# A change to a kernel

A Trainium2 kernel in Tile. Each change is traced through the code before it is run; then its result is given, and at the end why.

## The inputs

From the reference program:

~~~python
D_MODEL = 2048
BATCH = 1
SEQ = 256
DEPTH = 2
GRID_W = 64
CTX_LEN = 256
EXPAND = 2
D_INNER = EXPAND * D_MODEL
A_WIDTH = D_INNER // 2
H_A = 8
DV_A = A_WIDTH // H_A
DK_A = DV_A // 2
QK_WIDTH = H_A * DK_A
B_WIDTH = D_INNER - A_WIDTH
G_B = 8
GB_DIM = B_WIDTH // G_B
EVEN_IN = 2 * QK_WIDTH + 2 * A_WIDTH + 2 * B_WIDTH
C_WIDTH = D_INNER
ODD_IN = 4 * C_WIDTH
CONV_W = 3
CHUNK = 128
ROPE_BASE = 10000.0
EPS = 1e-6
N_EVEN = (DEPTH + 1) // 2
N_ODD = DEPTH // 2
kernel_name = "hybrid_retnet_fnet_shortconv_prefix_dit"
_drawn_inputs = setup_inputs
def setup_inputs(seed: int = 0) -> dict:
    key = jax.random.key(seed)
    ks = jax.random.split(key, 15)
    def nrm(k, shape, scale):
        return jax.random.normal(k, shape, jnp.float32) * scale
    base = jnp.asarray(np.log(-np.log1p(-2.0 ** (-5.0 - np.arange(H_A)))), jnp.float32)
    return {
        'x': nrm(ks[0], (BATCH, SEQ, D_MODEL), 1.0),
        'c': nrm(ks[1], (BATCH, D_MODEL), 1.0),
        'ctx': nrm(ks[2], (BATCH, CTX_LEN, D_MODEL), 1.0),
        'c_ctx': nrm(ks[3], (D_MODEL,), 1.0),
        'ada_w': nrm(ks[4], (DEPTH, D_MODEL, 3 * D_MODEL), 0.5 * D_MODEL ** -0.5),
        'ada_b': nrm(ks[5], (DEPTH, 3 * D_MODEL), 0.02),
        'norm_w': 1.0 + nrm(ks[6], (DEPTH, D_MODEL), 0.02),
        'ev_w_in': nrm(ks[7], (N_EVEN, D_MODEL, EVEN_IN), D_MODEL ** -0.5),
        'ret_decay_logit': base[None, None, :] + nrm(ks[8], (N_EVEN, 2, H_A), 0.1),
        'fno_w': nrm(ks[9], (N_EVEN, G_B, GB_DIM, GB_DIM), GB_DIM ** -0.5),
        'ev_w_out': nrm(ks[10], (N_EVEN, D_INNER, D_MODEL), D_INNER ** -0.5),
        'od_w_in': nrm(ks[11], (N_ODD, D_MODEL, ODD_IN), D_MODEL ** -0.5),
        'conv_w': nrm(ks[12], (N_ODD, CONV_W, C_WIDTH), CONV_W ** -0.5),
        'od_w_out': nrm(ks[13], (N_ODD, C_WIDTH, D_MODEL), C_WIDTH ** -0.5),
        'final_norm_w': 1.0 + nrm(ks[14], (D_MODEL,), 0.02),
    }
def setup_inputs(seed=0):
    import zlib
    import numpy as np
    out = dict(_drawn_inputs(seed))
    spreads = {}
    factors = {'norm_w': 4.967, 'final_norm_w': 2.785}
    for name, (base, spread) in spreads.items():
        noise = np.random.default_rng([zlib.crc32(name.encode()), seed]).standard_normal(out[name].shape)
        drawn = base * np.exp(spread * noise) if base else spread * noise
        out[name] = __import__('jax').numpy.asarray(drawn.astype(out[name].dtype))
    for name, factor in factors.items():
        out[name] = (out[name] * factor).astype(out[name].dtype)
    return out
~~~

## The kernel

This version passes the check below. Parts that the changes do not touch are left out, as marked.

~~~python
from contextlib import ExitStack
import numpy as np
import concourse.bass as bass
from concourse import mybir
F32 = mybir.dt.float32
F32R = mybir.dt.float32r
AF = mybir.ActivationFunctionType
ALU = mybir.AluOpType
AX = mybir.AxisListType
D = 2048
T = 256
H = 8
DK = 128
P = 128
EPS = 1e-6
C_C, C_CC, C_AB0, C_NW0, C_ABG, C_NW1, C_FNW, C_LOG, C_CV = 0, 16, 32, 64, 80, 144, 160, 176, 192
N_COLS = 288
K_D, K_CK, K_SK, K_CQ, K_SQ, K_SEL = 0, 512, 768, 1024, 1280, 1536
N_CST = 1538
def body(tc, a, out):
    nc = tc.nc
    es = ExitStack()
    with es:
# ... lines 24 to 32 stand in the diff
            nc.tensor.matmul(o, l, r, start=start, stop=stop, skip_group_check=True)
        def sub(o, x, hi):
            nc.vector.tensor_tensor(o, x, hi.bitcast(F32), op=ALU.subtract)
        def mul(o, x, y):
            nc.vector.tensor_tensor(o, x, y, op=ALU.mult)
# ... lines 38 to 44 stand in the diff
        nc.vector.memset(eps[:], EPS)
        gv = const.tile([P, 64], F32, name="gv")
        mods = const.tile([P, 64], F32, name="mods")
        lg = const.tile([P, 48], F32, name="lg")
        sc32 = const.tile([P, 16, 32], F32, name="sc32")
        def load_raw(src):
            raw = wp.tile([P, 2048], F32, tag="raw", name="raw")
            nc.sync.dma_start(raw[:], src)
            return raw
        def split_w(raw):
            parts = []
            for hf in range(2):
                sl = raw[:, hf * 1024:(hf + 1) * 1024]
                hi = wp.tile([P, 1024], F32R, tag="whi", name="whi")
                lo = wp.tile([P, 1024], F32R, tag="wlo", name="wlo")
                nc.scalar.copy(hi[:], sl)
# ... lines 61 to 70 stand in the diff
                raw = load_raw(wd[i0 + kt])
                bg()
                for hf, (hi, lo) in enumerate(split_w(raw)):
                    for k4 in range(4):
                        kc = kt * 8 + hf * 4 + k4
                        fst, lst = kc == 0, kc == nkt * 8 - 1
                        for t, st in zip(ps, streams):
                            x = st[kc // 2]
                            for m in range(2):
# ... lines 80 to 85 stand in the diff
            for kt in range(4):
                raw = load_raw(wd[i0 + kt])
                bg()
                for hf, (hi, lo) in enumerate(split_w(raw)):
                    for k2 in range(2):
                        kc = kt * 4 + hf * 2 + k2
                        fst, lst = kc == 0, kc == 15
                        wh, wl = hi[:, k2 * 512:k2 * 512 + 512], lo[:, k2 * 512:k2 * 512 + 512]
                        for t, st in zip(ps, streams):
                            x = st[kc // 2]
                            for m in range(2):
                                xh = x[:, kc % 2, m * 128:m * 128 + 128]
                                xl = x[:, kc % 2, 256 + m * 128:256 + m * 128 + 128]
# ... lines 99 to 104 stand in the diff
            nc.scalar.copy(r[:], t[:, :, 256:512])
            s = pool.tile([P, 2, 256], F32, tag=name, bufs=bufs, name=name)
            add(s[:], t[:, :, 0:256], r[:])
            return s
        def rstd_bc(pool, ps_sum, n):
            r = pool.tile([P, 256], F32, tag="rstd", bufs=2, name="rstd")
            nc.scalar.activation(r[:], ps_sum, AF.Sqrt, bias=eps[:], scale=1.0 / n)
            nc.vector.reciprocal(r[:], r[:])
            return r
        def modulate(pool, dst, x, col, shift, rs):
            t = pool.tile([P, 256], F32, tag="modt", bufs=3, name="modt")
            nc.vector.scalar_tensor_tensor(t[:], x, col, rs[:], op0=ALU.mult, op1=ALU.mult)
            nc.scalar.activation(dst[:, 0:256], t[:], AF.Identity, bias=shift)
            nc.vector.scalar_tensor_tensor(dst[:, 256:512], t[:], shift, dst[:, 0:256].bitcast(F32),
                                           op0=ALU.add, op1=ALU.subtract)
        def split_act(dst, y):
            nc.scalar.copy(dst[:, :, 0:256], y)
            sub(dst[:, :, 256:512], y, dst[:, :, 0:256])
        hx = [act_tile(f"hx{e}", f"hx{e}") for e in range(8)]
        hc = [act_tile(f"c{e}", f"hc{e}") for e in range(8)]
# ... lines 125 to 202 stand in the diff
                raw = load_raw(a["adaT"][j])
                nc.vector.tensor_tensor_reduce(out=raw[:], in0=raw[:], in1=scb[:], scale=1.0, scalar=0.0,
                                               op0=ALU.mult, op1=ALU.add, accum_out=gv[:, j:j + 1])
            return f
        tasks.extend(mk_task(j) for j in range(64))
        nc.scalar.activation(lg[:, 0:16], cols[:, C_LOG:C_LOG + 16], AF.Exp)
        nc.vector.tensor_scalar(lg[:, 16:32], lg[:, 0:16], 256.0 * -1.0, None, op0=ALU.mult)
        nc.vector.tensor_scalar(lg[:, 32:48], lg[:, 0:16], -1.0, None, op0=ALU.mult)
        tabD = cst[:, K_D:K_D + 512]
        def masks(h):
            m = rp.tile([P, 4, 256], F32, tag="m4", bufs=2, name="mask")
            t1 = rp.tile([P, 512], F32, tag="t2", bufs=5, name="mt")
            t2 = rp.tile([P, 512], F32, tag="t2", bufs=5, name="mt")
            mx = m[:, 0:2, :].rearrange("p a b -> p (a b)")
            mc = m[:, 2:4, :].rearrange("p a b -> p (a b)")
            nc.vector.tensor_scalar(t1[:], tabD, 0.0, lg[:, 32 + h:33 + h], op0=ALU.max, op1=ALU.mult)
            nc.vector.tensor_scalar(t2[:], tabD, 0.0, lg[:, 8 + h:9 + h], op0=ALU.min, op1=ALU.mult)
            add(t1[:], t1[:], t2[:])
            nc.scalar.activation(mx, t1[:], AF.Exp)
            nc.scalar.activation(t2[:], tabD, AF.Exp, scale=lg[:, 32 + h:33 + h], bias=lg[:, 16 + h:17 + h])
            nc.scalar.activation(mc, tabD, AF.Exp, scale=lg[:, 8 + h:9 + h], bias=lg[:, 24 + h:25 + h])
            add(mc, mc, t2[:])
            return m
        def rope(t, tag, cc, ss):
            sw = rp.tile([P, 2, 256], F32, tag="t2", bufs=5, name="sw")
            nc.scalar.copy(sw[0:64, :, :], t[64:128, :, :])
            nc.scalar.copy(sw[64:128, :, :], t[0:64, :, :])
            o = rp.tile([P, 2, 256], F32, tag=tag, bufs=1, name=tag)
            mul(o[:], t, cst[:, cc:cc + 256].unsqueeze(1).to_broadcast([P, 2, 256]))
# ... lines 232 to 264 stand in the diff
            nc.scalar.activation(g[:], s[:], AF.Silu)
            return g
        w0 = a["w0"]
# ... lines 268 to 296 stand in the diff
            for hh in range(2):
# ... lines 298 to 365 stand in the diff
                            c0 = cs * 256 + d * 128
                            zh_, zl_ = zh[:, c, c0:c0 + 128], zl[:, c, c0:c0 + 128]
                            ph_, pl_ = ph[:, c, cs * 256:cs * 256 + 256], pl[:, c, cs * 256:cs * 256 + 256]
                            mm(o, zh_, ph_, n == 0, False)
# ... lines 370 to 379 stand in the diff
        add(mods[:], gv[:], cols[:, C_ABG:C_ABG + 64])
        nc.vector.scalar_tensor_tensor(mods[:, 16:32], mods[:, 16:32], 1.0, cols[:, C_NW1:C_NW1 + 16],
                                       op0=ALU.add, op1=ALU.mult)
        l1 = es.enter_context(tc.tile_pool(name="l1", bufs=1))
        x1 = [l1.tile([P, 2, 256], F32, name=f"x1_{b}") for b in range(8)]
        def residual(t, b, gcol, xin, dst, acc):
            s = lr(l1, t)
            sq = l1.tile([P, 2, 256], F32, tag="t2", bufs=5, name="sq")
            for m in range(2):
                nc.vector.scalar_tensor_tensor(dst[:, m, :], s[:, m, :], mods[:, gcol + 2 * b + m:gcol + 2 * b + m + 1],
                                               xin[:, m, :], op0=ALU.mult, op1=ALU.add)
            if b == 0:
                nc.scalar.square(acc[:], dst[:])
            else:
                nc.scalar.square(sq[:], dst[:])
                add(acc[:], acc[:], sq[:])
        def total(acc):
            ps = psum("tot")
            mm(ps[:, 0, 0:256], ones[:], acc[:, 0, :], True, False)
# ... lines 399 to 410 stand in the diff
            modulate(l1, h1[kc // 2][:, kc % 2, :], x1[kc // 2][:, kc % 2, :], mods[:, 16 + kc:17 + kc],
                     mods[:, 32 + kc:33 + kc], rs1)
        w1 = a["w1"]
        y1 = []
        for b in range(16):
            tcg, = group_t(w1, b * 8, 2, [h1])
            scg = lr(l1, tcg, "scg", 2)
            txt, = group_t(w1, b * 8 + 2, 2, [h1])
            z = lr(l1, txt, "z", 2)
            mul(z[:], z[:], scg[:])
            cv = l1.tile([P, 2, 256], F32, tag="cv", bufs=2, name="cv")
            for m in range(2):
                w = [cols[:, C_CV + j * 32 + 2 * b + m:C_CV + j * 32 + 2 * b + m + 1] for j in range(3)]
                z4 = z[:, m, :].rearrange("p (r w) -> p r w", w=64)
                c4 = cv[:, m, :].rearrange("p (r w) -> p r w", w=64)
                nc.vector.tensor_scalar(cv[:, m, :], z[:, m, :], w[1], None, op0=ALU.mult)
                nc.vector.scalar_tensor_tensor(c4[:, :, 1:64], z4[:, :, 0:63], w[0], c4[:, :, 1:64],
                                               op0=ALU.mult, op1=ALU.add)
                nc.vector.scalar_tensor_tensor(c4[:, :, 0:63], z4[:, :, 1:64], w[2], c4[:, :, 0:63],
                                               op0=ALU.mult, op1=ALU.add)
            tbg, = group_t(w1, b * 8 + 4, 2, [h1])
            sbg = lr(l1, tbg)
            mul(cv[:], cv[:], sbg[:])
            tg, = group_t(w1, b * 8 + 6, 2, [h1])
            sg = silu_lr(l1, tg, "t2", 5)
            mul(cv[:], cv[:], sg[:])
            y1.append(act_tile(f"a{b}" if b < 8 else f"c{b - 8}", f"y1_{b}"))
            split_act(y1[b], cv[:])
        acc1 = l1.tile([P, 2, 256], F32, tag="acc", name="acc1")
        for b in range(8):
            t, = group_t(a["w1o"], 4 * b, 4, [y1])
            residual(t, b, 48, x1[b], x1[b], acc1)
        rs2 = total(acc1)
        for b in range(8):
            o = l1.tile([P, 2, 256], F32, tag="t2", bufs=5, name="fo")
            for m in range(2):
                nc.vector.scalar_tensor_tensor(o[:, m, :], x1[b][:, m, :], cols[:, C_FNW + 2 * b + m:C_FNW + 2 * b + m + 1],
                                               rs2[:], op0=ALU.mult, op1=ALU.mult)
            nc.sync.dma_start(out[:, 2 * b:2 * b + 2, :], o[:])
def _tile_t(w):
    k = w.shape[0] // 1024
    return w.reshape(k, 8, P, 256).transpose(0, 2, 1, 3).reshape(k, P, 2048)
def _tile_n(w):
    return w.reshape(4, 4, P, 512).transpose(0, 2, 1, 3).reshape(4, P, 2048)
def _col(v):
    return v.reshape(-1, P).T
def _layout(i):
    f = {n: np.asarray(v) for n, v in i.items()}
    ada, w0, w1 = f["ada_w"], f["ev_w_in"][0], f["od_w_in"][0]
    ab = f["ada_b"]
    a = {}
    a["xT"] = f["x"][0].T.reshape(16, P, T).transpose(1, 0, 2)
    a["ctxT"] = f["ctx"][0].T.reshape(16, P, T).transpose(1, 0, 2)
    conv = np.concatenate([_col(f["conv_w"][0, j]) for j in range(3)], axis=1)
    a["cols"] = np.concatenate([
        _col(f["c"][0]), _col(f["c_ctx"]), _col(ab[0, D:2 * D]), _col(ab[0, 0:D]), _col(f["norm_w"][0]),
        _col(ab[0, 2 * D:]), _col(ab[1, D:2 * D]), _col(ab[1, 0:D]), _col(ab[1, 2 * D:]),
        _col(f["norm_w"][1]), _col(f["final_norm_w"]),
        np.broadcast_to(f["ret_decay_logit"][0].reshape(1, 16), (P, 16)), conv], axis=1)
    a["cb"] = np.broadcast_to(f["c"][0][None, :], (P, D))
    s = np.stack([ada[0][:, D:2 * D], ada[0][:, 0:D]])
    s = s.reshape(2, 4, 4, P, 8, 256).transpose(4, 1, 3, 2, 0, 5)
    a["ada0"] = s.reshape(32, P, 2048)
    g = np.concatenate([ada[0][:, 2 * D:].T, ada[1][:, D:2 * D].T, ada[1][:, 0:D].T, ada[1][:, 2 * D:].T])
    a["adaT"] = g.reshape(64, P, D)
    qo, ko, vo, gao, uo, gbo = 0, 1024, 2048, 4096, 6144, 8192
    st = np.concatenate([w0[:, ko:ko + 256], w0[:, qo:qo + 256], w0[:, vo:vo + 512]], axis=1)
    a["w0s"] = st.reshape(8, 2, P, 1024).transpose(0, 2, 1, 3).reshape(8, P, 2048)
    ts = []
    for pr in range(4):
        if pr:
            ts.append(_tile_t(w0[:, ko + 256 * pr:ko + 256 * pr + 256]))
            ts.append(_tile_t(w0[:, qo + 256 * pr:qo + 256 * pr + 256]))
            ts.append(_tile_n(w0[:, vo + 512 * pr:vo + 512 * pr + 512]))
        for hh in range(2):
            o = gao + 512 * pr + 256 * hh
            ts.append(_tile_t(w0[:, o:o + 256]))
    for gp in range(4):
        ts.append(_tile_n(w0[:, uo + 512 * gp:uo + 512 * gp + 512]))
        for gg in range(2):
            o = gbo + 512 * gp + 256 * gg
            ts.append(_tile_t(w0[:, o:o + 256]))
    a["w0"] = np.concatenate(ts)
    a["w0o"] = np.concatenate([_tile_t(f["ev_w_out"][0][:, 256 * b:256 * b + 256]) for b in range(8)])
    ts = []
    for b in range(16):
        for part in (1, 2, 0, 3):
            ts.append(_tile_t(w1[:, part * 4096 + 256 * b:part * 4096 + 256 * b + 256]))
    a["w1"] = np.concatenate(ts)
    a["w1o"] = np.concatenate([_tile_t(f["od_w_out"][0][:, 256 * b:256 * b + 256]) for b in range(8)])
    a["fno"] = f["fno_w"][0].reshape(8, 2, P, 256).transpose(0, 2, 1, 3)
# ... lines 502 to 507 left out
    cs, sn = np.cos(ang).T.astype(np.float32), np.sin(ang).T.astype(np.float32)
    ck = np.concatenate([cs, cs])
# ... lines 510 to 514 left out
    a["cst"] = np.concatenate([dd.transpose(1, 0, 2).reshape(P, 512), ck, sk, ck * ks, sk * ks, sel], axis=1)
    l = np.arange(256)
    th = 2 * np.pi * ((l[:, None] * l[None, :]) % 256) / 256
    dft = np.concatenate([np.cos(th) / 16, np.sin(th) / 16], axis=1).astype(np.float32)
    a["dft"] = dft.reshape(2, P, 512).transpose(1, 0, 2)
    return {n: np.ascontiguousarray(v, dtype=np.float32) for n, v in a.items()}
def kernel(**inputs):
# ... lines 522 to 532 left out
    return np.ascontiguousarray(o.transpose(1, 0, 2).reshape(D, T).T)[None]
~~~

## The check

Each version is built for the chip and then run in the instruction-level simulator with its race detector on. The run must end, and the outputs must be finite and agree with the reference within bounds. A version can fail by a data race, a semaphore race, a deadlock, NaN or inf, wrong values, a read of memory that it has not written, or a refusal by the build. The simulator fills memory that was never written with NaN and refuses most reads of bytes that still belong to an earlier tile. Tile gives a tile its slot at its first write; tiles of one tag take their slots in the order in which the code first writes them, while other ready work may be reordered; a deadlock over slots is found when the kernel is built.

## Change 1, to the kernel above

~~~diff
--- before.py
+++ after.py
@@ -24,9 +24,12 @@
         const = es.enter_context(tc.tile_pool(name="const", bufs=1))
         acts = es.enter_context(tc.tile_pool(name="acts", bufs=1))
         wp = es.enter_context(tc.tile_pool(name="wp", bufs=3))
-        pp = es.enter_context(tc.tile_pool(name="pp", bufs=4, space=bass.MemoryType.PSUM))
+        pp = es.enter_context(tc.tile_pool(name="pp", bufs=3, space=bass.MemoryType.PSUM))
+        ap = es.enter_context(tc.tile_pool(name="ap", bufs=2, space=bass.MemoryType.PSUM))
         def psum(name):
             return pp.tile([P, 2, 512], F32, tag="ps", name=name)
+        def bank(name):
+            return ap.tile([P, 512], F32, tag="bk", name=name)
         def act_tile(tag, name):
             return acts.tile([P, 2, 512], F32R, tag=tag, name=name)
         def mm(o, l, r, start, stop):
@@ -38,7 +41,7 @@
         def add(o, x, y):
             nc.vector.tensor_tensor(o, x, y, op=ALU.add)
         cols = const.tile([P, N_COLS], F32, name="cols")
-        nc.scalar.dma_start(cols[:], a["cols"])
+        nc.sync.dma_start(cols[:], a["cols"])
         ones = const.tile([P, P], F32, name="ones")
         nc.vector.memset(ones[:], 1.0)
         eps = const.tile([P, 1], F32, name="eps")
@@ -61,10 +64,15 @@
                 sub(lo[:], sl, hi[:])
                 parts.append((hi, lo))
             return parts
-        tasks = []
+        tasks, stages = [], []
         def bg():
             if tasks:
                 tasks.pop(0)()
+        def hook():
+            if stages:
+                f = stages.pop(0)
+                if f is not None:
+                    f()
         def group_t(wd, i0, nkt, streams):
             ps = [psum("gT") for _ in streams]
             for kt in range(nkt):
@@ -80,6 +88,7 @@
                                 c0 = k4 * 256 + m * 128
                                 mm(t[:, m, :], hi[:, c0:c0 + 128], x[:, kc % 2, :], fst, False)
                                 mm(t[:, m, 0:256], lo[:, c0:c0 + 128], x[:, kc % 2, 0:256], False, lst)
+                    hook()
             return ps
         def group_n(wd, i0, streams):
             ps = [psum("gN") for _ in streams]
@@ -99,6 +108,7 @@
                                 mm(t[:, m, :], xh, wh, fst, False)
                                 mm(t[:, m, :], xl, wh, False, False)
                                 mm(t[:, m, :], xh, wl, False, lst)
+                    hook()
             return ps
         def lr(pool, t, name="t2", bufs=5):
             r = pool.tile([P, 2, 256], F32, tag="t2", bufs=5, name="lr_r")
@@ -125,78 +135,114 @@
         r_es = ExitStack()
         rp = r_es.enter_context(tc.tile_pool(name="ret", bufs=1))
         cst = rp.tile([P, N_CST], F32, name="cst")
+        nc.sync.dma_start(cst[:], a["cst"])
         xT = [acts.tile([P, 4, 256], F32, tag=f"a{q}", name=f"xT{q}") for q in range(4)]
         cT = [acts.tile([P, 4, 256], F32, tag=f"a{4 + q}", name=f"cT{q}") for q in range(4)]
-        for q in range(4):
-            nc.scalar.dma_start(xT[q][:], a["xT"][:, q * 4:q * 4 + 4, :])
-        for q in range(4):
-            nc.scalar.dma_start(cT[q][:], a["ctxT"][:, q * 4:q * 4 + 4, :])
-        nc.scalar.dma_start(cst[:], a["cst"])
+        def load_x(tiles, src):
+            for q in range(4):
+                nc.sync.dma_start(tiles[q][:], src[:, q * 4:q * 4 + 4, :])
+        def load_ada(e):
+            return [load_raw(a["ada0"][e * 4 + kq]) for kq in range(4)]
+        def norm_sums(tiles, rs):
+            ps = bank("stat")
+            for q in range(4):
+                sq = rp.tile([P, 4, 256], F32, tag="m4", bufs=2, name="sq4")
+                nc.scalar.square(sq[:], tiles[q][:])
+                for k in range(4):
+                    mm(ps[:, 0:256], ones[:], sq[:, k, :], q == 0 and k == 0, q == 3 and k == 3)
+            nc.scalar.activation(rs[:], ps[:, 0:256], AF.Sqrt, bias=eps[:], scale=1.0 / D)
+            nc.vector.reciprocal(rs[:], rs[:])
         scol = const.tile([P, 32], F32, name="scol")
         nc.scalar.activation(scol[:], cols[:, C_C:C_C + 32], AF.Silu)
         nc.vector.tensor_copy(sc32[:, :, 0:16], scol[:, 0:16].unsqueeze(2).to_broadcast([P, 16, 16]))
         nc.vector.tensor_copy(sc32[:, :, 16:32], scol[:, 16:32].unsqueeze(2).to_broadcast([P, 16, 16]))
         nc.vector.tensor_scalar(cols[:, C_AB0:C_AB0 + 16], cols[:, C_AB0:C_AB0 + 16], 1.0, None, op0=ALU.add)
-        stat = psum("stat")
         rs_x = rp.tile([P, 256], F32, tag="rstd", bufs=2, name="rs_x")
         rs_c = rp.tile([P, 256], F32, tag="rstd", bufs=2, name="rs_c")
-        for s, (src, rs) in enumerate(((xT, rs_x), (cT, rs_c))):
-            for q in range(4):
-                sq = rp.tile([P, 4, 256], F32, tag="m4", bufs=2, name="sq4")
-                nc.scalar.square(sq[:], src[q][:])
-                for k in range(4):
-                    mm(stat[:, s, 0:256], ones[:], sq[:, k, :], q == 0 and k == 0, q == 3 and k == 3)
-            nc.scalar.activation(rs[:], stat[:, s, 0:256], AF.Sqrt, bias=eps[:], scale=1.0 / D)
-            nc.vector.reciprocal(rs[:], rs[:])
-        pk = psum("pk")
-        pq = psum("pq")
-        pvx = psum("pvx")
-        pvc = None
-        for e in range(8):
-            for kq in range(4):
-                raw = load_raw(a["ada0"][e * 4 + kq])
-                for t in range(4):
-                    mm(pq[32 * t:32 * t + 32, 1, :], sc32[:, kq * 4 + t, :], raw[:, t * 512:t * 512 + 512],
-                       kq == 0, kq == 3)
+        load_x(xT, a["xT"])
+        norm_sums(xT, rs_x)
+        pk, pvx, pvc = psum("pk"), psum("pvx"), psum("pvc")
+        gp, pq = bank("gemv"), bank("pq")
+        def gemv(raw, kq):
+            for t in range(4):
+                mm(gp[32 * t:32 * t + 32, :], sc32[:, kq * 4 + t, :], raw[:, t * 512:t * 512 + 512], kq == 0, kq == 3)
+        def gather():
             gs = rp.tile([P, 512], F32, tag="t2", bufs=5, name="gs")
-            nc.vector.tensor_copy(gs[:], pq[:, 1, :])
+            nc.vector.tensor_copy(gs[:], gp[:])
+            return gs
+        def modulation(e, gs):
             for n in range(4):
-                mm(pq[:, 1, 2 * n:2 * n + 2], gs[:, n * 128:n * 128 + 128], cst[:, K_SEL:K_SEL + 2], True, True)
+                mm(gp[:, 2 * n:2 * n + 2], gs[:, n * 128:n * 128 + 128], cst[:, K_SEL:K_SEL + 2], True, True)
             md = rp.tile([P, 4, 2], F32, tag="md", bufs=2, name="md")
-            add(md[:, 0:2, :], pq[:, 1, 0:4].rearrange("p (n s) -> p n s", s=2),
+            add(md[:, 0:2, :], gp[:, 0:4].rearrange("p (n s) -> p n s", s=2),
                 cols[:, C_AB0 + 2 * e:C_AB0 + 2 * e + 2].unsqueeze(2).to_broadcast([P, 2, 2]))
-            add(md[:, 2:4, :], pq[:, 1, 4:8].rearrange("p (n s) -> p n s", s=2),
+            add(md[:, 2:4, :], gp[:, 4:8].rearrange("p (n s) -> p n s", s=2),
                 cols[:, C_AB0 + 16 + 2 * e:C_AB0 + 18 + 2 * e].unsqueeze(2).to_broadcast([P, 2, 2]))
             mul(md[:, 0:2, :], md[:, 0:2, :],
                 cols[:, C_NW0 + 2 * e:C_NW0 + 2 * e + 2].unsqueeze(2).to_broadcast([P, 2, 2]))
-            raw = load_raw(a["w0s"][e])
-            if pvc is None:
-                pvc = psum("pvc")
-            for k2, (hi, lo) in enumerate(split_w(raw)):
+            return md
+        def mod_stream(e, md, s):
+            dst, src, rs = ((hx, xT, rs_x), (hc, cT, rs_c))[s]
+            for k2 in range(2):
                 kc = 2 * e + k2
-                fst, lst = kc == 0, kc == 15
-                for s, (dst, src, rs) in enumerate(((hx, xT, rs_x), (hc, cT, rs_c))):
-                    modulate(rp, dst[e][:, k2, :], src[kc // 4][:, kc % 4, :], md[:, k2, s:s + 1],
-                             md[:, 2 + k2, s:s + 1], rs)
-                for s, st in enumerate((hx, hc)):
-                    xh, xl = st[e][:, k2, 0:256], st[e][:, k2, 256:512]
-                    blocks = [(0, pk, s, 0), (128, pk, s, 1)]
-                    if s == 0:
-                        blocks += [(256, pq, 0, 0), (384, pq, 0, 1)]
-                    for c0, t, b, m in blocks:
-                        o = t[:, b, m * 256:m * 256 + 256]
-                        mm(o, hi[:, c0:c0 + 128], xh, fst and m == 0, False)
-                        mm(o, hi[:, c0:c0 + 128], xl, False, False)
-                        mm(o, lo[:, c0:c0 + 128], xh, False, lst)
-                    t = (pvx, pvc)[s]
-                    for m in range(2):
-                        xh = st[e][:, k2, m * 128:m * 128 + 128]
-                        xl = st[e][:, k2, 256 + m * 128:256 + m * 128 + 128]
-                        mm(t[:, m, :], xh, hi[:, 512:1024], fst, False)
-                        mm(t[:, m, :], xl, hi[:, 512:1024], False, False)
-                        mm(t[:, m, :], xh, lo[:, 512:1024], False, lst)
+                modulate(rp, dst[e][:, k2, :], src[kc // 4][:, kc % 4, :], md[:, k2, s:s + 1],
+                         md[:, 2 + k2, s:s + 1], rs)
+        def main_k(e, w, s, blocks):
+            for k2, (hi, lo) in enumerate(w):
+                kc = 2 * e + k2
+                x = (hx, hc)[s][e]
+                xh, xl = x[:, k2, 0:256], x[:, k2, 256:512]
+                for c0, t, m in blocks:
+                    o = t[:, m * 256:m * 256 + 256]
+                    mm(o, hi[:, c0:c0 + 128], xh, kc == 0 and m == 0, False)
+                    mm(o, hi[:, c0:c0 + 128], xl, False, False)
+                    mm(o, lo[:, c0:c0 + 128], xh, False, kc == 15)
+        def main_v(e, w, s):
+            t = (pvx, pvc)[s]
+            for k2, (hi, lo) in enumerate(w):
+                kc = 2 * e + k2
+                x = (hx, hc)[s][e]
+                for m in range(2):
+                    xh, xl = x[:, k2, m * 128:m * 128 + 128], x[:, k2, 256 + m * 128:256 + m * 128 + 128]
+                    mm(t[:, m, :], xh, hi[:, 512:1024], kc == 0, False)
+                    mm(t[:, m, :], xl, hi[:, 512:1024], False, False)
+                    mm(t[:, m, :], xh, lo[:, 512:1024], False, kc == 15)
+        kq_x = [(0, pk[:, 0, :], 0), (128, pk[:, 0, :], 1), (256, pq, 0), (384, pq, 1)]
+        k_c = [(0, pk[:, 1, :], 0), (128, pk[:, 1, :], 1)]
+        raws = load_ada(0)
+        for kq in range(4):
+            gemv(raws[kq], kq)
+        gs = gather()
+        md = modulation(0, gs)
+        mod_stream(0, md, 0)
+        w = split_w(load_raw(a["w0s"][0]))
+        load_x(cT, a["ctxT"])
+        for e in range(8):
+            more = e < 7
+            if e:
+                mod_stream(e, md, 1)
+            raws = load_ada(e + 1) if more else None
+            main_k(e, w, 0, kq_x)
+            if more:
+                gemv(raws[0], 0)
+            main_v(e, w, 0)
+            if e == 0:
+                norm_sums(cT, rs_c)
+                mod_stream(0, md, 1)
+            if more:
+                for kq in range(1, 4):
+                    gemv(raws[kq], kq)
+                gs = gather()
+                wn = split_w(load_raw(a["w0s"][e + 1]))
+            main_k(e, w, 1, k_c)
+            if more:
+                md = modulation(e + 1, gs)
+                mod_stream(e + 1, md, 0)
+            main_v(e, w, 1)
+            if more:
+                w = wn
         scb = const.tile([P, 2048], F32, name="scb")
-        nc.scalar.dma_start(scb[:], a["cb"])
+        nc.sync.dma_start(scb[:], a["cb"])
         nc.scalar.activation(scb[:], scb[:], AF.Silu)
         def mk_task(j):
             def f():
@@ -232,33 +278,32 @@
             mul(sw[:], sw[:], cst[:, ss:ss + 256].unsqueeze(1).to_broadcast([P, 2, 256]))
             add(o[:], o[:], sw[:])
             return o
-        def retention(pr, q, k, kc, v, sga, yA):
-            for hh in range(2):
-                h = 2 * pr + hh
-                m = masks(h)
-                S = psum("S")
-                for jc in range(4):
-                    src = k if jc < 2 else kc
-                    mm(S[:, jc // 2, (jc % 2) * 256:(jc % 2) * 256 + 256],
-                       src[:, hh, (jc % 2) * 128:(jc % 2) * 128 + 128], q[:, hh, :], True, True)
-                sm = rp.tile([P, 4, 256], F32, tag="m4", bufs=2, name="sm")
-                mul(sm[:].rearrange("p a b -> p (a b)"), S[:].rearrange("p a b -> p (a b)"),
-                    m[:].rearrange("p a b -> p (a b)"))
-                o = psum("o")
+        def retention(hh, m, q, k, kc, v):
+            got = {}
+            def scores():
+                for j2, src in enumerate((k, kc)):
+                    S = bank("S")
+                    for jc in range(2):
+                        mm(S[:, jc * 256:jc * 256 + 256], src[:, hh, jc * 128:jc * 128 + 128], q[:, hh, :], True, True)
+                    mx = m[:, 2 * j2:2 * j2 + 2, :].rearrange("p a b -> p (a b)")
+                    mul(mx, S[:], mx)
+            def values():
+                o = got["o"] = bank("o")
+                vv = v()
                 for e in range(2):
                     for jc in range(4):
-                        mm(o[:, 0, e * 256:e * 256 + 256], v[:, jc, hh * 256 + e * 128:hh * 256 + e * 128 + 128],
-                           sm[:, jc, :], jc == 0, jc == 3)
-                o2 = o[:, 0, :].rearrange("p (e t) -> p e t", e=2)
-                sq = rp.tile([P, 2, 256], F32, tag="t2", bufs=5, name="sq")
-                nc.scalar.square(sq[:], o2)
+                        mm(o[:, e * 256:e * 256 + 256], vv[:, jc, hh * 256 + e * 128:hh * 256 + e * 128 + 128],
+                           m[:, jc, :], jc == 0, jc == 3)
+                sq = got["sq"] = rp.tile([P, 2, 256], F32, tag="t2", bufs=5, name="sq")
+                nc.scalar.square(sq[:], o[:].rearrange("p (e t) -> p e t", e=2))
                 add(sq[:, 0, :], sq[:, 0, :], sq[:, 1, :])
-                mm(o[:, 1, 0:256], ones[:], sq[:, 0, :], True, True)
-                rs = rstd_bc(rp, o[:, 1, 0:256], 256)
-                t = rp.tile([P, 2, 256], F32, tag="t2", bufs=5, name="ot")
-                mul(t[:], o2, rs[:].unsqueeze(1).to_broadcast([P, 2, 256]))
-                mul(t[:], t[:], sga[hh][:])
-                split_act(yA[h], t[:])
+            def norm():
+                ps = bank("ss")
+                mm(ps[:, 0:256], ones[:], got["sq"][:, 0, :], True, True)
+                rs = rstd_bc(rp, ps[:, 0:256], 256)
+                t = got["t"] = rp.tile([P, 2, 256], F32, tag="ot", bufs=2, name="ot")
+                mul(t[:], got["o"][:].rearrange("p (e t) -> p e t", e=2), rs[:].unsqueeze(1).to_broadcast([P, 2, 256]))
+            return scores, values, norm, got
         def silu_lr(pool, t, tag, nb=2):
             s = lr(pool, t)
             g = pool.tile([P, 2, 256], F32, tag=tag, bufs=nb, name=tag)
@@ -268,29 +313,32 @@
         iw = 0
         yA = [None] * 8
         for pr in range(4):
+            mk = [masks(2 * pr), masks(2 * pr + 1)]
+            vbox = []
             if pr == 0:
-                pk_x = pk[:, 0, :].rearrange("p (m t) -> p m t", m=2)
-                pk_c = pk[:, 1, :].rearrange("p (m t) -> p m t", m=2)
-                pq_x = pq[:, 0, :].rearrange("p (m t) -> p m t", m=2)
                 kc = rp.tile([P, 2, 256], F32, tag="kc", bufs=1, name="kc")
-                nc.scalar.copy(kc[:], pk_c)
-                k = rope(pk_x, "k", K_CK, K_SK)
-                q = rope(pq_x, "q", K_CQ, K_SQ)
-                pv = [pvx, pvc]
+                nc.scalar.copy(kc[:], pk[:, 1, :].rearrange("p (m t) -> p m t", m=2))
+                k = rope(pk[:, 0, :].rearrange("p (m t) -> p m t", m=2), "k", K_CK, K_SK)
+                q = rope(pq[:].rearrange("p (m t) -> p m t", m=2), "q", K_CQ, K_SQ)
             else:
                 tk, tkc = group_t(w0, iw, 2, [hx, hc])
                 iw += 2
                 k = rope(lr(rp, tk)[:], "k", K_CK, K_SK)
-                r = rp.tile([P, 2, 256], F32, tag="t2", bufs=5, name="lr_r")
-                nc.scalar.copy(r[:], tkc[:, :, 256:512])
-                kc = rp.tile([P, 2, 256], F32, tag="kc", bufs=1, name="kc")
-                add(kc[:], tkc[:, :, 0:256], r[:])
+                kc = lr(rp, tkc, "kc", 1)
                 tq, = group_t(w0, iw, 2, [hx])
                 iw += 2
                 q = rope(lr(rp, tq)[:], "q", K_CQ, K_SQ)
+            h0, h1 = [retention(hh, mk[hh], q, k, kc, lambda: vbox[0]) for hh in range(2)]
+            if pr == 0:
+                pv = [pvx, pvc]
+                stages += [None, h0[0], h1[0], h0[1], h0[2], h1[1], None, h1[2]]
+            else:
+                stages += [None, h0[0], None, h1[0], None, None, None, None]
+                stages += [None, h0[1], None, h0[2], None, h1[1], None, h1[2]]
                 pv = group_n(w0, iw, [hx, hc])
                 iw += 4
             v = rp.tile([P, 4, 512], F32, tag="v", bufs=1, name="v")
+            vbox.append(v)
             nc.scalar.copy(v[:, 0:2, :], pv[0][:])
             nc.scalar.copy(v[:, 2:4, :], pv[1][:])
             sga = []
@@ -298,68 +346,65 @@
                 tg, = group_t(w0, iw, 2, [hx])
                 iw += 2
                 sga.append(silu_lr(rp, tg, "sga"))
-            for hh in range(2):
-                yA[2 * pr + hh] = act_tile(f"a{2 * pr + hh}", f"yA{2 * pr + hh}")
-            retention(pr, q, k, kc, v, sga, yA)
+            for hh, hd in enumerate((h0, h1)):
+                y = yA[2 * pr + hh] = act_tile(f"a{2 * pr + hh}", f"yA{2 * pr + hh}")
+                t = hd[3]["t"]
+                mul(t[:], t[:], sga[hh][:])
+                split_act(y, t[:])
         r_es.close()
         f_es = ExitStack()
         fp = f_es.enter_context(tc.tile_pool(name="fou", bufs=1))
         tr = fp.tile([P, 2, 512], F32, tag="ul", name="tr")
-        nc.scalar.dma_start(tr[:], a["dft"])
+        nc.sync.dma_start(tr[:], a["dft"])
         th = fp.tile([P, 2, 512], F32R, name="th")
         tl = fp.tile([P, 2, 512], F32R, name="tl")
         nc.scalar.copy(th[:], tr[:])
         sub(tl[:], tr[:], th[:])
-        yB = [None] * 8
-        for gp in range(4):
-            pu, = group_n(w0, iw, [hx])
-            iw += 4
-            uh = fp.tile([P, 2, 512], F32R, tag="uh", name="uh")
-            ul = fp.tile([P, 2, 512], F32R, tag="ul", name="ul")
-            nc.scalar.copy(uh[:], pu[:])
-            sub(ul[:], pu[:], uh[:])
-            for gg in range(2):
-                g = 2 * gp + gg
-                tg, = group_t(w0, iw, 2, [hx])
-                iw += 2
-                sgb = silu_lr(fp, tg, "sgb", 1)
-                wr = fp.tile([P, 2, 256], F32, tag="t2", bufs=5, name="wr")
-                nc.scalar.dma_start(wr[:], a["fno"][g])
+        ys = yA + [None] * 8
+        def fourier(g):
+            got = {}
+            def tables():
                 wgh = fp.tile([P, 2, 256], F32R, tag="wgh", name="wgh")
                 wgl = fp.tile([P, 2, 256], F32R, tag="wgl", name="wgl")
+                wr = got["wr"]
                 nc.scalar.copy(wgh[:], wr[:])
                 sub(wgl[:], wr[:], wgh[:])
-                pz = psum("pz")
+                zh = fp.tile([P, 2, 512], F32R, tag="zh", name="zh")
+                zl = fp.tile([P, 2, 512], F32R, tag="zl", name="zl")
                 for c in range(2):
+                    pz = bank("pz")
                     for cs in range(2):
-                        o = pz[:, c, cs * 256:cs * 256 + 256]
+                        o = pz[:, cs * 256:cs * 256 + 256]
                         for c2 in range(2):
                             c0 = cs * 256 + c * 128
                             mm(o, th[:, c2, c0:c0 + 128], wgh[:, c2, :], c2 == 0, False)
                             mm(o, tl[:, c2, c0:c0 + 128], wgh[:, c2, :], False, False)
                             mm(o, th[:, c2, c0:c0 + 128], wgl[:, c2, :], False, c2 == 1)
-                zh = fp.tile([P, 2, 512], F32R, tag="zh", name="zh")
-                zl = fp.tile([P, 2, 512], F32R, tag="zl", name="zl")
-                nc.scalar.copy(zh[:, :, 0:256], pz[:, :, 0:256])
-                sub(zl[:, :, 0:256], pz[:, :, 0:256], zh[:, :, 0:256])
-                nc.scalar.activation(zh[:, :, 256:512], pz[:, :, 256:512], AF.Copy, scale=-1.0)
-                nc.vector.scalar_tensor_tensor(zl[:, :, 256:512], pz[:, :, 256:512], -1.0,
-                                               zh[:, :, 256:512].bitcast(F32), op0=ALU.mult, op1=ALU.subtract)
-                pP = psum("pP")
-                for ch in range(2):
-                    c0 = gg * 256 + ch * 128
-                    for lc in range(2):
-                        o = pP[:, ch, :]
-                        mm(o, uh[:, lc, c0:c0 + 128], th[:, lc, :], lc == 0, False)
-                        mm(o, ul[:, lc, c0:c0 + 128], th[:, lc, :], False, False)
-                        mm(o, uh[:, lc, c0:c0 + 128], tl[:, lc, :], False, lc == 1)
+                    nc.scalar.copy(zh[:, c, 0:256], pz[:, 0:256])
+                    sub(zl[:, c, 0:256], pz[:, 0:256], zh[:, c, 0:256])
+                    nc.scalar.activation(zh[:, c, 256:512], pz[:, 256:512], AF.Copy, scale=-1.0)
+                    nc.vector.scalar_tensor_tensor(zl[:, c, 256:512], pz[:, 256:512], -1.0,
+                                                   zh[:, c, 256:512].bitcast(F32), op0=ALU.mult, op1=ALU.subtract)
+                got["z"] = zh, zl
+            def tokens():
+                uh, ul = ubox[-1]
                 ph = fp.tile([P, 2, 512], F32R, tag="ph", name="ph")
                 pl = fp.tile([P, 2, 512], F32R, tag="pl", name="pl")
-                nc.scalar.copy(ph[:], pP[:])
-                sub(pl[:], pP[:], ph[:])
-                py = psum("py")
+                for ch in range(2):
+                    pP = bank("pP")
+                    c0 = (g % 2) * 256 + ch * 128
+                    for lc in range(2):
+                        mm(pP[:], uh[:, lc, c0:c0 + 128], th[:, lc, :], lc == 0, False)
+                        mm(pP[:], ul[:, lc, c0:c0 + 128], th[:, lc, :], False, False)
+                        mm(pP[:], uh[:, lc, c0:c0 + 128], tl[:, lc, :], False, lc == 1)
+                    nc.scalar.copy(ph[:, ch, :], pP[:])
+                    sub(pl[:, ch, :], pP[:], ph[:, ch, :])
+                got["p"] = ph, pl
+            def product():
+                (zh, zl), (ph, pl) = got["z"], got["p"]
+                py = got["y"] = bank("py")
                 for d in range(2):
-                    o = py[:, 0, d * 256:d * 256 + 256]
+                    o = py[:, d * 256:d * 256 + 256]
                     n = 0
                     for c in range(2):
                         for cs in range(2):
@@ -370,10 +415,41 @@
                             mm(o, zh_, pl_, False, False)
                             mm(o, zl_, ph_, False, n == 3)
                             n += 1
+            def gate(sgb):
                 y = fp.tile([P, 2, 256], F32, tag="t2", bufs=5, name="yf")
-                mul(y[:], py[:, 0, :].rearrange("p (d t) -> p d t", d=2), sgb[:])
-                yB[g] = act_tile(f"c{g}", f"yB{g}")
-                split_act(yB[g], y[:])
+                mul(y[:], got["y"][:].rearrange("p (d t) -> p d t", d=2), sgb[:])
+                ys[8 + g] = act_tile(f"c{g}", f"yB{g}")
+                split_act(ys[8 + g], y[:])
+            def load():
+                wr = got["wr"] = fp.tile([P, 2, 256], F32, tag="wr", bufs=1, name="wr")
+                nc.sync.dma_start(wr[:], a["fno"][g])
+            return load, tables, tokens, product, gate
+        ubox = []
+        last = None
+        for gp in range(4):
+            g0, g1 = fourier(2 * gp), fourier(2 * gp + 1)
+            g0[0]()
+            stages += [None, last, None, None, g0[1], None, None, None]
+            stages += [None, g0[2], None, g0[3], None, g1[1], g1[2], None]
+            pu, = group_n(w0, iw, [hx])
+            iw += 4
+            uh = fp.tile([P, 2, 512], F32R, tag="uh", name="uh")
+            ul = fp.tile([P, 2, 512], F32R, tag="ul", name="ul")
+            nc.scalar.copy(uh[:], pu[:])
+            sub(ul[:], pu[:], uh[:])
+            ubox.append((uh, ul))
+            g1[0]()
+            tg, = group_t(w0, iw, 2, [hx])
+            iw += 2
+            g0[4](silu_lr(fp, tg, "sgb", 1))
+            tg, = group_t(w0, iw, 2, [hx])
+            iw += 2
+            sgb = silu_lr(fp, tg, "sgb", 1)
+            def last(g1=g1, sgb=sgb):
+                g1[3]()
+                g1[4](sgb)
+        stages += [None, last]
+        t_out, = group_t(a["w0o"], 0, 4, [ys])
         while tasks:
             bg()
         f_es.close()
@@ -399,12 +475,12 @@
             mm(ps[:, 0, 0:256], ones[:], acc[:, 1, :], False, True)
             return rstd_bc(l1, ps[:, 0, 0:256], D)
         acc0 = l1.tile([P, 2, 256], F32, tag="acc", name="acc0")
-        ys = yA + yB
         for b in range(8):
             xr = l1.tile([P, 2, 256], F32, tag="t2", bufs=5, name="xr")
-            nc.scalar.dma_start(xr[:], a["xT"][:, 2 * b:2 * b + 2, :])
-            t, = group_t(a["w0o"], 4 * b, 4, [ys])
-            residual(t, b, 0, xr, x1[b], acc0)
+            nc.sync.dma_start(xr[:], a["xT"][:, 2 * b:2 * b + 2, :])
+            if b:
+                t_out, = group_t(a["w0o"], 4 * b, 4, [ys])
+            residual(t_out, b, 0, xr, x1[b], acc0)
         rs1 = total(acc0)
         h1 = [act_tile(f"hx{e}", f"h1_{e}") for e in range(8)]
         for kc in range(16):
~~~

### Trace

1. The hunks in order.
   - The pools: `pp` drops to bufs=3 (two banks each), and a new pool `ap` has bufs=2, tag "bk", one bank each. The `cols` load moves to the sync queue.
   - `stages`/`hook()` are added, with one call per half in `group_t` and `group_n`.
   - The prologue is rewritten: `load_x`, `norm_sums`, `gemv`, `gather`, `modulation`, `mod_stream`, `main_k`, `main_v`. Banks "stat", "gemv", "pq" and again "stat" all use tag "bk"; `pk`, `pvx` and `pvc` use tag "ps".
   - Retention is split into `scores`, `values` and `norm` (banks S, o, ss; new tag "ot").
   - The pair loop takes `masks` early (tag "m4"), fills `stages`, and multiplies by `sga` afterwards.
   - Fourier is split into stages (banks pz, pP, py; new tag "wr"). The first output `group_t` moves ahead of `f_es.close()`.
   - The residual loop reuses `t_out`.

2. PSUM space. `pp` takes 3 × 2 = 6 banks and `ap` takes 2 × 1 = 2, so 8 of the 8 banks are used. This fits exactly. `[P, 512]` in F32 is 2048 bytes, one bank.

3. Tag "ps" in the prologue. `pk, pvx, pvc` take all three slots until pair 0 reads them. Nothing in the e loop calls `psum`, so no fourth claim arises there. In pair 0 the first `group_t` (for sga) needs one slot. `pk` frees after the `kc` and `rope` reads, which depend only on finished prologue work. No trouble.

4. Tag "bk" in the prologue, in order of first write:
   - `norm_sums(xT, rs_x)` writes stat1.
   - `gemv(raws[0], 0)` writes `gp`.
   - `main_k(0, w, 0, kq_x)` writes `pq`, through `(256, pq, 0)`.
   - `if e == 0: norm_sums(cT, rs_c)` calls `bank("stat")` again and writes stat2.

   Two slots exist. stat1 takes slot 0, and its last reader is the Sqrt activation, so it frees. `gp` takes slot 1. `pq` takes slot 0 after stat1. stat2 then needs `gp` or `pq` to be released.

5. When does `gp` end? It is one tile, allocated once by `gp, pq = bank("gemv"), bank("pq")`. Its accessors are `gemv`, `gather` and `modulation` for e = 0 and, through `modulation(e + 1, gs)`, for 1 to 7. The last read is the add in `modulation(7)`. `pq` is written in `main_k(e, w, 0, kq_x)` for e = 0 to 7 and read last in pair 0 by `rope(pq[:]...)`. Both tiles are live across stat2's place in the code.

6. Could the scheduler run all later uses of `gp` before stat2, since ready work may be reordered? That would need `modulation(1)` to `modulation(7)` to complete without stat2's result.
   - `md` has `bufs=2`: md0 and md1 take the two slots, and md2 needs md0 or md1 released.
   - md0 is read by `mod_stream(0, md, 1)` and md1 by `mod_stream(1, md, 1)`, whose `modulate` reads `rs_c`.
   - `rs_c` is written by `nc.scalar.activation(rs[:], ps[:, 0:256], AF.Sqrt, ...)` from stat2.

   So md2 waits on stat2. The add in `modulation(2)` is a reader of `gp`, so `gp` cannot be released before stat2 runs. That closes a cycle: stat2 → release of `gp` → `modulation(2)` → md0's or md1's slot → `mod_stream(0, md, 1)` or `mod_stream(1, md, 1)` → `rs_c` → stat2.

7. Could `pq` be released instead? Its matmuls for e = 2 read hx[2], written by `mod_stream(2, md, 0)` from md2, which step 6 shows stuck. Its last read in `rope` comes after all of them. The same cycle holds.

8. An independent leg uses the weights. `whi` has 3 slots: `split_w` of w0s[0] takes two and that of w0s[1] needs two. The fourth needs a half of w[0] released, and that half is read by `main_k(0, w, 1, k_c)`, which reads hc[0] and so `rs_c`. Reordering has no way round this leg either.

9. Could stat2 be first written before `pq`? Tiles of one tag are first written in code order, and `main_k(0, w, 0, kq_x)` stands above `norm_sums(cT, rs_c)` in the e = 0 trip. Even in the other order three live tiles would not be demanded at once only if stat2 came first, and it does not. The finding stands.

10. `load_ada`: four raws in 3 slots. The fourth load waits for `gemv(raws[0], 0)`, which for e = 0 needs only `sc32`, raw 0 and `gp`. For later e it needs `gp` after `gather` and `modulation`. The DMA is a separate instruction from that matmul, so by itself this resolves.

11. Hooks. `group_t` with nkt=2 calls 4, `group_n` calls 8. Pair 0 stages 8 entries and runs two sga groups: 8. Pairs 1 to 3 stage 16 and run 8 + 4 + 4: 16. `h0[1]` at index 9 runs after `vbox.append(v)`, which follows `group_n`. `h1[2]` sits at the last index, before `hd[3]["t"]`. The counts agree.

12. Fourier stages number 16 per gp over 8 + 4 + 4 hooks. `g0[3]` at index 11 is the fourth hook of the first `group_t`, before `g0[4](...)`. `tokens` at index 9 follows `ubox.append`. `g1[2]` at index 14 finishes before the next uh. The final `[None, last]` fills `ys[15]` at the second hook, while `group_t(a["w0o"], 0, 4, [ys])` first reads ys[15] at kc = 30. Holds.

13. Masks: `masks(2 * pr)` and `masks(2 * pr + 1)` take both "m4" slots. `mul(mx, S[:], mx)` works in place elementwise with one PSUM input, legal for VectorE, since the Trainium skill's PSUM page allows one tensor input from PSUM. "bk" during retention holds at most o and ss together, or two S tiles. No third lives at once.

14. Engine operands of the new prologue are legal: `gp[32 * t:32 * t + 32, :]` lands on partitions 0, 32, 64 and 96, and the quadrants are independent for `first_mm`. `add(md..., gp...)` has one PSUM input.

15. Weighing. The single fault is the slot cycle on tag "bk": three live banks (`gp`, `pq`, second "stat") in two slots, at e = 0. It does not depend on timing, because steps 6 to 8 close every reordering. It would be met while the build allocates slots, before any value is computed. Later stages looked sound. The forecast is a deadlock over slots found at build.

Verdict before the run: it deadlocks (chance of passing: 3 in 100).

### Result

The version deadlocked.

~~~text
DeadlockException: Deadlock detected!
Tile sq4_269 (needed by I-270, InstActivation from kernel.py::150) is waiting for a slot of tag 'm4' of pool 'ret' (bufs=2); all of that tag's slots are held by sq4_257, sq4_263.
Tile stat_256 (needed by I-259, InstMatmult from kernel.py::36) is waiting for a slot of tag 'bk' of pool 'ap' (bufs=2); all of that tag's slots are held by gemv_150, pq_151.
Tile whi_311 (needed by I-313, InstTensorCopy from kernel.py::63) is waiting for a slot of tag 'whi' (without tag= or offset=, a tile's tag is its name) of pool 'wp' (bufs=3); all of that tag's slots are held by whi_196, whi_200, whi_307.
Tile md_451 (needed by I-452, InstTensorTensor from kernel.py::42) is waiting for a slot of tag 'md' (without tag= or offset=, a tile's tag is its name) of pool 'ret' (bufs=2); all of that tag's slots are held by md_182, md_331.
Tile raw_485 (needed by I-486, InstDMACopy from kernel.py::55) is waiting for a slot of tag 'raw' (without tag= or offset=, a tile's tag is its name) of pool 'wp' (bufs=3); all of that tag's slots are held by raw_305, raw_425, raw_483.
If the tiles on a line above must be live at the same time, raise bufs= for their tag or give some of them another tag.
  line 605, in kernel: with tile.TileContext(nc) as tc:
~~~

## Trying a fix

Steps 4 to 8 found this fault. The message's `stat_256` is step 4's stat2, waiting on tag 'bk' of `ap` (bufs=2), both slots held by `gemv_150` and `pq_151`. The lines on `sq4_269`, `whi_311`, `md_451` and `raw_485` are work queued behind it. A repair can give stat2 a slot elsewhere.

~~~diff
--- before.py
+++ after.py
@@ -145,11 +145,11 @@
             return [load_raw(a["ada0"][e * 4 + kq]) for kq in range(4)]
         def norm_sums(tiles, rs):
-            ps = bank("stat")
+            ps = psum("stat")
             for q in range(4):
                 sq = rp.tile([P, 4, 256], F32, tag="m4", bufs=2, name="sq4")
                 nc.scalar.square(sq[:], tiles[q][:])
                 for k in range(4):
-                    mm(ps[:, 0:256], ones[:], sq[:, k, :], q == 0 and k == 0, q == 3 and k == 3)
-            nc.scalar.activation(rs[:], ps[:, 0:256], AF.Sqrt, bias=eps[:], scale=1.0 / D)
+                    mm(ps[:, 0, 0:256], ones[:], sq[:, k, :], q == 0 and k == 0, q == 3 and k == 3)
+            nc.scalar.activation(rs[:], ps[:, 0, 0:256], AF.Sqrt, bias=eps[:], scale=1.0 / D)
             nc.vector.reciprocal(rs[:], rs[:])
         scol = const.tile([P, 32], F32, name="scol")
~~~

First writes on tag "ps" become stat, `pk`, `pvx`, second stat, `pvc`. The second stat can reuse the first one's slot, and `pvc` takes its slot after the Sqrt read, so three slots suffice. Tag "bk" then holds only `gp` and `pq`, and PSUM stays at 8 banks. The "whi" and "raw" waits have readers that need nothing queued behind them. SBUF counts to just under 208 KiB with "ot" added; that tight total and the untested later stages are the remaining risk. Chance of passing: 81 in 100.

The patched version passed the check.

The pass confirms that moving both sums to tag "ps" cures the fault, and that three slots there suffice. It shows no second fault; the patched version was not run on a chip. The wait of `pvc` for the second sum's slot adds no order: `pvc` is first written from hc[0], which already needs `rs_c`, and so the Sqrt. Given up is only the one-bank placing: each sum now claims a two-bank slot. Writing the sums into `pvx` and `pvc` themselves may be another repair.

## Why change 1 failed

A tile keeps its slot until its last accessor, and a first write waits when every slot of its tag is held; the message states the wait and names the holders, and the lifetimes come from the code. If each holder's last use needs the waiting tile's result, no reordering helps. Before the change one "stat" tile with two banks served both sums, written before `pk` in a pool of four.

On a chip. The build stops while the instructions are being ordered, so no program exists and nothing reaches a chip.

The trace in hindsight. Steps 4 to 7 decided the case and hold; step 8's `whi` leg is also printed in the message. The recount agrees: 8 PSUM banks, three `whi` slots against four halves, 8 and 16 stages against the same number of hooks. The pass of the patched version, which leaves retention and the Fourier stages alone, settles the doubts closed in steps 10 to 14 as far as the simulator goes. The trace named no second fault.

To carry over. When a change puts more tiles under one tag or gives the tag fewer slots, in PSUM or SBUF, list the tiles of that tag still live at each new first write, including accumulators that live across the whole loop. If these and the new tile together exceed `bufs`, check whether any holder can finish without the waiting tile.
